# A change to a kernel

A Trainium2 kernel in raw Bass for eight cores. Each change is traced through the code before it is run; then its result is given, and at the end why.

## The inputs

From the reference program:

~~~python
D_MODEL = 1024
BATCH = 1
SEQ = 512
DEPTH = 2
N_EVEN = (DEPTH + 1) // 2
N_ODD = DEPTH // 2
D_FF = 2816
MIX_WIDTH = D_MODEL
ATTN_WIDTH = MIX_WIDTH // 2
DIFF_HEADS = 4
DIFF_HEAD_DIM = ATTN_WIDTH // (2 * DIFF_HEADS)
DIFF_V_DIM = 2 * DIFF_HEAD_DIM
POOL_WIDTH = MIX_WIDTH - ATTN_WIDTH
POOL_GROUPS = 4
POOL_GROUP_DIM = POOL_WIDTH // POOL_GROUPS
POOL_WINDOWS = (2, 4, 8, 16)
EVEN_IN = 3 * ATTN_WIDTH + POOL_WIDTH
CONV_WIDTH = 3
CONV_DIM = D_MODEL
Q_BLOCK = 128
EPS = 1e-6
kernel_name = "hybrid_diffattn_pool_shortconv_macaron"
_drawn_inputs = setup_inputs
def setup_inputs(seed: int = 0) -> dict:
    key = jax.random.key(seed)
    ks = iter(jax.random.split(key, 32))
    f32 = jnp.float32
    def nrm(shape, fan_in):
        return jax.random.normal(next(ks), shape, f32) * (fan_in ** -0.5)
    def gain(shape):
        return jnp.ones(shape, f32) + 0.05 * jax.random.normal(next(ks), shape, f32)
    return {
        "x": jax.random.normal(next(ks), (BATCH, SEQ, D_MODEL), f32),
        "ffn1_norm": gain((DEPTH, D_MODEL)),
        "ffn1_w_gate": nrm((DEPTH, D_MODEL, D_FF), D_MODEL),
        "ffn1_w_up": nrm((DEPTH, D_MODEL, D_FF), D_MODEL),
        "ffn1_w_down": nrm((DEPTH, D_FF, D_MODEL), D_FF),
        "ffn2_norm": gain((DEPTH, D_MODEL)),
        "ffn2_w_gate": nrm((DEPTH, D_MODEL, D_FF), D_MODEL),
        "ffn2_w_up": nrm((DEPTH, D_MODEL, D_FF), D_MODEL),
        "ffn2_w_down": nrm((DEPTH, D_FF, D_MODEL), D_FF),
        "mix_norm": gain((DEPTH, D_MODEL)),
        "even_w_in": nrm((N_EVEN, D_MODEL, EVEN_IN), D_MODEL),
        "even_w_out": nrm((N_EVEN, MIX_WIDTH, D_MODEL), MIX_WIDTH),
        "q_gain": gain((N_EVEN, DIFF_HEAD_DIM)),
        "k_gain": gain((N_EVEN, DIFF_HEAD_DIM)),
        "subln_gain": gain((N_EVEN, DIFF_V_DIM)),
        "lambda_q1": 0.1 * jax.random.normal(next(ks), (N_EVEN, DIFF_HEAD_DIM), f32),
        "lambda_k1": 0.1 * jax.random.normal(next(ks), (N_EVEN, DIFF_HEAD_DIM), f32),
        "lambda_q2": 0.1 * jax.random.normal(next(ks), (N_EVEN, DIFF_HEAD_DIM), f32),
        "lambda_k2": 0.1 * jax.random.normal(next(ks), (N_EVEN, DIFF_HEAD_DIM), f32),
        "w_pool": nrm((N_EVEN, POOL_GROUPS, POOL_GROUP_DIM, POOL_GROUP_DIM), POOL_GROUP_DIM),
        "pool_scale": gain((N_EVEN, POOL_WIDTH)),
        "odd_w_in": nrm((N_ODD, D_MODEL, 3 * CONV_DIM), D_MODEL),
        "conv_w": nrm((N_ODD, CONV_WIDTH, CONV_DIM), CONV_WIDTH),
        "odd_w_out": nrm((N_ODD, CONV_DIM, D_MODEL), CONV_DIM),
    }
def setup_inputs(seed=0):
    import zlib
    import numpy as np
    out = dict(_drawn_inputs(seed))
    spreads = {}
    factors = {'lambda_k2': 3.644}
    for name, (base, spread) in spreads.items():
        noise = np.random.default_rng([zlib.crc32(name.encode()), seed]).standard_normal(out[name].shape)
        drawn = base * np.exp(spread * noise) if base else spread * noise
        out[name] = __import__('jax').numpy.asarray(drawn.astype(out[name].dtype))
    for name, factor in factors.items():
        out[name] = (out[name] * factor).astype(out[name].dtype)
    return out
~~~

## The kernel

This version passes the check below. Parts that the changes do not touch are left out, as marked.

~~~python
from contextlib import ExitStack
import numpy as np
from concourse import mybir
F32 = mybir.dt.float32
F32R = mybir.dt.float32r
ALU = mybir.AluOpType
ACT = mybir.ActivationFunctionType
AX_X = mybir.AxisListType.X
CORES = 8
P = 128
D = 1024
T = 512
FF = 2816
NB = D // P
TB = T // P
FT = FF // P
GROUPS = (4, 3, 3, 3, 3, 3, 3)
HEADS = 4
HD = 64
WINDOWS = (2, 4, 8, 16)
CONV = 3
EPS = 1e-6
X_BLOCKS = (0, 1, 2, 4, 6, 8)
LAM_INIT = 0.8 - 0.6
MASKED = -1e30
OWN = T // CORES
ROWS = OWN + CONV - 1
POOL_ROWS = ROWS + max(WINDOWS) - 1
UNIT = 8 * P
CHUNK = 512
HALVES = D // CHUNK
HALF_NB = NB // 2
CHUNKS = [(c, min(CHUNK, FF - c)) for c in range(0, FF, CHUNK)]
RAW = 20
GX_SLOTS = 8
X_SLOTS = 2
EXTRA = GX_SLOTS + X_SLOTS
SPLIT = 4
MORE_SPLIT = 3
LAG = 2
LEAD = 3
PAIR_LEAD = 5
LAST_LEAD = 7
FFN_UNITS = 3 * D * FF // (P * UNIT)
U_GU = [3 * sum(GROUPS[:q]) for q in range(len(GROUPS))]
U_DOWN = [u + 2 * tiles for u, tiles in zip(U_GU, GROUPS)]
U_K = FFN_UNITS
U_Q = U_K + 4
U_V = U_Q + 4
U_U = U_V + 4
U_EVEN_OUT = U_U + 4
U_FFN = [U_EVEN_OUT + 8, U_EVEN_OUT + 8 + FFN_UNITS]
U_ODD = U_FFN[1] + FFN_UNITS
U_ODD_OUT = U_ODD + 24
U_FFN.append(U_ODD_OUT + 8)
ODD_ORDER = (("c", 0), ("h", 0), ("c", 1), ("h", 1), ("b", 0), ("b", 1))
ODD_END = {which: U_ODD + 4 * (i + 1) for i, which in enumerate(ODD_ORDER)}
ODD_END["c", 0] += 2
UNITS = U_FFN[2] + FFN_UNITS
FFN_GU = 2 * NB * FF // UNIT
FFN_DOWN = FFN_UNITS - FFN_GU
FIRST_EXTRA = U_U + RAW
BEFORE_X = 10
FIRST_MORE = U_EVEN_OUT + 4
MORE_OVER_H = 2
WHOLE = {U_EVEN_OUT, U_EVEN_OUT + 1}
WHOLE |= {U_FFN[2] + u for u in (1, 3, 4, 9, 17, 25, 33)}
N_NORMS = 6
COL_CONV = N_NORMS * NB
COL_PSCALE = COL_CONV + CONV * NB
COL_QGAIN = COL_PSCALE + HEADS
COL_KGAIN, COL_SUB, N_COLS = COL_QGAIN + 1, COL_QGAIN + 2, COL_QGAIN + 3
TURN_NORM = (2, 3, 4, 5)
FIRST_TILES = 2
FIRST_KS = ((0, 1), (2, 3), (4, 5), (6, 7))
WARM = 14
GATE_BANKS = (0, 2)
DOWN_BANKS = (4, 5, 6, 7)
SPREAD_BANK = 7
SUMS_AT, SPREAD_AT = 0, NB - 2
KV_BANK, Q_BANK, STAT_BANK, U_BANK = 0, 4, 5, 7
X_OWN_BANK = 6
KT_BANKS = (6, 7)
QT_BANK = 4
SCORE_BANK = 4
POOL_BANK = 7
WT_BANKS = (6, 6, 3, 3)
O_BANKS, OT_BANKS = (0, 2), (1, 3)
EVEN_OUT = ((0, 4), (0, 6), (1, 4), (0, 0), (1, 0), (0, 2), (1, 6), (1, 2))
PAIR_HEADS = 2
TURN_BANKS = (4, 5)
RES_BANKS = (6, 7)
ODD_BANKS = ((0, 1, 2), (6, 7, 3))
ZT_BANK, BT_BANK = 4, 5
FACTOR_BANK = 3
def tile_bank(t):
    return (*GATE_BANKS, DOWN_BANKS[0])[t] if t <= FIRST_TILES else GATE_BANKS[(t - FIRST_TILES - 1) % 2]
def tile_end(t, u, kinds):
    return u + kinds if t >= FIRST_TILES else len(FIRST_KS)
def down_order(tiles):
    early = range(len(DOWN_BANKS))
    return ([(m, k) for m in early for k in range(tiles - 1)] + [(m, tiles - 1) for m in early]
            + [(m, k) for m in range(len(DOWN_BANKS), NB) for k in range(tiles)])
def stream_plan():
    units = []
    def tile(name, layer, col):
        units.append([(name, layer, k, col, P) for k in range(NB)])
    def rows(name, layer, k, nk, col, width=CHUNK):
        units.append([(name, layer, k + j, col, width) for j in range(nk)])
    def chunk(name, layer, col, width=CHUNK, ks=(0, NB)):
        nk = UNIT // width
        for k in range(ks[0], ks[1], nk):
            rows(name, layer, k, nk, col, width)
    def ffn(which, layer):
        gate, up, down = (f"{which}_w_{kind}" for kind in ("gate", "up", "down"))
        for ks in ((0, HALF_NB), (HALF_NB, NB)):
            chunk(gate, layer, 0, CHUNK, ks)
            chunk(up, layer, 0, CHUNK, ks)
        for col, width in CHUNKS[1:]:
            chunk(gate, layer, col, width)
            chunk(up, layer, col, width)
        for n in range(HALVES):
            chunk(down, layer, n * CHUNK, CHUNK, (0, FT))
    def out_projection(name, order):
        for ks in order:
            for n in range(HALVES):
                chunk(name, 0, n * CHUNK, CHUNK, ks)
    for q, n in enumerate(GROUPS):
        first = sum(GROUPS[:q])
        if q == 0:
            for ks in FIRST_KS:
                units.append([(f"ffn1_w_{kind}", 0, k, t * P, P)
                              for k in ks for t in range(FIRST_TILES) for kind in ("gate", "up")])
        for t in range(max(first, FIRST_TILES), first + n):
            for kind in ("gate", "up"):
                tile(f"ffn1_w_{kind}", 0, t * P)
        tiles = [("ffn1_w_down", 0, first + k, m * P, P) for m, k in down_order(n)]
        for i in range(0, len(tiles), UNIT // P):
            units.append(tiles[i:i + UNIT // P])
    for col in (1, 0, 2, 3):
        chunk("even_w_in", 0, col * CHUNK)
    for n, k in EVEN_OUT:
        rows("even_w_out", 0, k, 2, n * CHUNK)
    ffn("ffn2", 0)
    ffn("ffn1", 1)
    for which, half in ODD_ORDER:
        col = "bch".index(which) * D + half * CHUNK
        if (which, half) == ("c", 0):
            for ks in ((0, HALF_NB), (HALF_NB, NB)):
                chunk("odd_w_in", 0, col, CHUNK, ks)
                chunk("odd_w_in", 0, col + D, CHUNK, ks)
        elif (which, half) != ("h", 0):
            chunk("odd_w_in", 0, col)
    out_projection("odd_w_out", ((0, HALF_NB), (HALF_NB, NB)))
    ffn("ffn2", 1)
    return units
def raw_slots():
    slots, uses, before = [], [], []
    last, count = {}, {}
    oldest = [u % RAW for u in sorted(range(FIRST_EXTRA, FIRST_EXTRA + RAW), key=lambda u: u + 3 * (u - RAW in WHOLE))]
    ring = []
    for i in range(GX_SLOTS // 2):
        ring += [RAW + 2 * i, RAW + 2 * i + 1, oldest[i]]
    ring += oldest[GX_SLOTS // 2:BEFORE_X] + [RAW + GX_SLOTS + i for i in range(X_SLOTS)] + oldest[BEFORE_X:]
    for u in range(UNITS):
        slot = u % RAW if u < FIRST_EXTRA else ring[(u - FIRST_EXTRA) % len(ring)]
        slots.append(slot)
        uses.append(count.get(slot, 0))
        before.append(last.get(slot))
        count[slot] = count.get(slot, 0) + 1
        last[slot] = u
    return slots, uses, before
def split_slots():
    slots, before, counts, last = [], [], [], {}
    count, first = 0, None
    for u in range(UNITS):
        if u in WHOLE:
            slots.append(None)
            before.append(None)
        else:
            if u < FIRST_MORE:
                slot = count % SPLIT
            else:
                first = count if first is None else first
                at = (count - first) % (SPLIT + MORE_SPLIT)
                slot = SPLIT + MORE_SPLIT - 1 - at if at < MORE_SPLIT else (first + at - MORE_SPLIT) % SPLIT
            slots.append(slot)
            before.append(last.get(slot))
            last[slot] = u
            count += 1
        counts.append(count)
    return slots, before, counts
def build(nc, x_in, stream, params, w_pool, lambdas, mask_in, windows_in, ident_in, pairs_in, halo_in, out):
    raw_slot, raw_use, slot_before = raw_slots()
    split_slot, split_before, split_count = split_slots()
    with ExitStack() as ctx:
        def sb(name, shape, dt=F32):
            return ctx.enter_context(nc.sbuf_tensor(name, shape, dt))
        def sem(name):
            return ctx.enter_context(nc.semaphore(name))
        with ExitStack() as later:
            def second_part(name, shape, dt=F32):
                return later.enter_context(nc.sbuf_tensor(name, shape, dt))
            raw_more = second_part("raw_more", [P, EXTRA, UNIT])
            split_more = second_part("split_more", [P, MORE_SPLIT, 2, UNIT], F32R)
        gx = sb("gx", [P, NB, 2, T], F32R)
        with ExitStack() as over_x:
            values = over_x.enter_context(nc.sbuf_tensor("values", [P, TB, T], F32))
            probs = over_x.enter_context(nc.sbuf_tensor("probs", [ROWS, 2, 2, T], F32))
        x = sb("x", [P, NB, T])
        with ExitStack() as over_h:
            def attention(name, shape):
                return over_h.enter_context(nc.sbuf_tensor(name, shape, F32))
            qk_tok = attention("qk_tok", [P, TB + 1, T])
            qk_square = attention("qk_square", [P, 2, T])
            qT = attention("qT", [P, HEADS, ROWS])
        h = sb("h", [P, GROUPS[0], 2, T], F32R)
        raw = sb("raw", [P, RAW, UNIT])
        whi = sb("whi", [P, SPLIT, UNIT], F32R)
        wlo = sb("wlo", [P, SPLIT, UNIT], F32R)
        with nc.sbuf_tensor("hs", [P, FT, 2, ROWS], F32R) as hs:
            pass
        with nc.sbuf_tensor("hs_pairs", [P, FT, 2, OWN], F32R) as hs_pairs:
            pass
        with nc.sbuf_tensor("kT", [P, HEADS, T], F32) as kT:
            pass
        R = sb("R", [P, T])
        acc = sb("acc", [P, T])
        gbuf = sb("gbuf", [P, T])
        ubuf = sb("ubuf", [P, T])
        squares = sb("squares", [P, 2, T])
        with nc.sbuf_tensor("gs_pairs", [P, NB, 2, OWN], F32R) as gs_pairs:
            pass
        with nc.sbuf_tensor("wT", [P, HEADS, TB, ROWS], F32) as wT:
            pass
        gs = sb("gs", [P, NB, 2, ROWS], F32R)
        with nc.sbuf_tensor("pool_w", [P, HEADS, P], F32) as pool_w:
            pass
        ys = sb("ys", [P, NB, 2, ROWS], F32R)
        g32 = sb("g32", [P, NB, ROWS])
        x_tok = sb("x_tok", [ROWS, D])
        with ExitStack() as over_tok:
            over_tok.enter_context(nc.sbuf_tensor("other_tok", [P, 3, CHUNK], F32))
            gx_own = over_tok.enter_context(nc.sbuf_tensor("gx_own", [P, NB, 2, POOL_ROWS], F32R))
        act_tok = sb("act_tok", [P, 2, CHUNK])
        hid_tok = sb("hid_tok", [P, 2, CHUNK])
        square_tok = sb("square_tok", [P, 2, CHUNK])
        u_tok = hid_tok[0:POOL_ROWS, 0, :]
        mask = act_tok[0:ROWS, 0, :]
        windows = act_tok[0:POOL_ROWS, 1, 0:HEADS * ROWS].rearrange("p (a n) -> p a n", n=ROWS)
        pairs = sb("pairs", [P, OWN])
        repeat = sb("repeat", [OWN, P])
        ident = sb("ident", [P, P])
        ones = sb("ones", [P, P])
        halo = sb("halo", [P, 1])
        cols = sb("cols", [P, N_COLS])
        ms4, Rc = (sb(n, [P, TB]) for n in ("ms4", "Rc"))
        qk_ss, qk_ms, qk_rs = (sb(n, [P, TB + 1, 2 * HEADS]) for n in ("qk_ss", "qk_ms", "qk_rs"))
        o_ss, o_ms, o_rs = (sb(n, [ROWS, HEADS]) for n in ("o_ss", "o_ms", "o_rs"))
        ss, ms1, R2 = (sb(n, [ROWS, w]) for n, w in (("ss", 2), ("ms1", 1), ("R2", 1)))
        R2_pairs = sb("R2_pairs", [P, 1])
        warm = sb("warm", [P, 1])
        minus_half = sb("minus_half", [P, 2 * HEADS])
        mx, nbias, sums, rec = (sb(n, [ROWS, 2, 2]) for n in ("mx", "nbias", "sums", "rec"))
        lam_rows = sb("lam_rows", [ROWS, 4, HD])
        lam_prod = sb("lam_prod", [ROWS, 2, HD])
        lam_sum = sb("lam_sum", [ROWS, 2])
        lam_exp = sb("lam_exp", [ROWS, 2])
        lam_pair = sb("lam_pair", [ROWS, 2])
        sub_gain = sb("sub_gain", [P, 1])
        zb = sb("zb", [P, HALVES, HALF_NB, ROWS])
        ps = ctx.enter_context(nc.psum_tensor("ps", [P, 8, T], F32))
        raw_in = [sem(f"raw_in{i}") for i in range(RAW + EXTRA)]
        x_in_done = [sem(f"x_in{i}") for i in range(len(X_BLOCKS) - 1)]
        first_half, hi_first, lo_first = (sem(n) for n in ("first_half", "hi_first", "lo_first"))
        cols_in, consts_in, stored = (sem(n) for n in ("cols_in", "consts_in", "stored"))
        (consts, hi_done, lo_done, w_used, xhi_done, sq_done, acc_zero, sq_added, gx_ready,
         norm_spread, norm_ms, norm_root, norm_diagonal, norm_ps, norm_ready, gate_scaled, up_scaled,
         silu_done, h_new, hhi_done,
         h_ready, down_ps, x_new, gx_own_ready, kv_ps) = (sem(n) for n in (
             "consts hi_done lo_done w_used xhi_done sq_done acc_zero sq_added gx_ready "
             "norm_spread norm_ms norm_root norm_diagonal norm_ps norm_ready gate_scaled up_scaled "
             "silu_done h_new hhi_done "
             "h_ready down_ps x_new gx_own_ready kv_ps").split())
        (lam_sum_ready, lam_exp_ready, norm_stats, rc_ms, rc_ready, qk_squared, qk_summed, qk_factors,
         qk_normed, x_own_ps, x_own_ready, u_taken, kT_ps, kT_ready, qT_ps, qT_ready, v_ready,
         scores_ready, bias_ready, exp_done, probs_ready, wT_ps, wT_ready, o_ps, o_squared, o_summed, o_factors,
         o_normed, oT_ps, y_hi, y_ready, pooled_ps, pooled_ready, pool_ps, pool_scaled, pool_hi,
         pool_ready) = (sem(n) for n in (
             "lam_sum_ready lam_exp_ready norm_stats rc_ms rc_ready qk_squared qk_summed qk_factors "
             "qk_normed x_own_ps x_own_ready u_taken kT_ps kT_ready qT_ps qT_ready v_ready "
             "scores_ready bias_ready exp_done probs_ready wT_ps wT_ready o_ps o_squared o_summed o_factors "
             "o_normed oT_ps y_hi y_ready pooled_ps pooled_ready pool_ps pool_scaled pool_hi "
             "pool_ready").split())
        (tok_new, tok_squared, tok_norm, xT_ps, g32_new, ghi_done, gs_ready, tok_silu,
         hid_new, hidT_ps, hs_hi, hs_ready, c_taken, z_new, b_taken, zT_ps, bT_ps, z_taken, conv_new, conv_hi,
         conv_ready, factor_ps, factor_ready, pair_gate, pair_up, pair_ps, pair_silu, pair_new, pair_hi,
         pair_ready, pair_low, step, pool_step) = (sem(n) for n in (
             "tok_new tok_squared tok_norm xT_ps g32_new ghi_done gs_ready tok_silu "
             "hid_new hidT_ps hs_hi hs_ready c_taken z_new b_taken zT_ps bT_ps z_taken conv_new conv_hi "
             "conv_ready factor_ps factor_ready pair_gate pair_up pair_ps pair_silu pair_new pair_hi "
             "pair_ready pair_low step pool_step").split())
        def raw_unit(u):
            slot = raw_slot[u]
            return raw[:, slot, :] if slot < RAW else raw_more[:, slot - RAW, :]
        def split_unit(u):
            slot = split_slot[u]
            if slot < SPLIT:
                return whi[:, slot, :], wlo[:, slot, :]
            return split_more[:, slot - SPLIT, 0, :], split_more[:, slot - SPLIT, 1, :]
        def splittable(u, used):
            return u < UNITS and (split_before[u] is None or split_before[u] < used)
        def down_last(q, m):
            i = down_order(GROUPS[q]).index((m, GROUPS[q] - 1))
            return U_DOWN[q] + i // (UNIT // P), i % (UNIT // P) == UNIT // P - 1
        def down_count(q, m):
            blocks = [(g, b) for g in range(q + 1) for b in range(NB) if g < q or b <= m]
            return sum(not down_last(g, b)[1] for g, b in blocks)
        def hidden_count(f, c):
            return len(CHUNKS) * f + c + 1
        def up_end(f, c):
            return U_FFN[f] + sum(2 * NB * width // UNIT for _, width in CHUNKS[:c + 1])
        def gate_end(f, c):
            return up_end(f, c) - (NB * CHUNKS[c][1] // UNIT if c else HALF_NB * CHUNK // UNIT)
        def turn_end(s, n):
            if s in (0, 3):
                return (U_EVEN_OUT, U_ODD_OUT)[s // 3] + 6 + 2 * n
            return U_FFN[{1: 0, 2: 1, 4: 2}[s]] + FFN_GU + (n + 1) * FFN_DOWN // HALVES
        def xT(n):
            return ps[:, TURN_BANKS[n], 0:HALF_NB * ROWS].rearrange("p (k n) -> p k n", n=ROWS)
        def spread(columns, width):
            return columns.unsqueeze(2).to_broadcast([P, columns.shape[1], width])
        block = ctx.enter_context(nc.Block())
        @block.sync
        def _(sp):
            def load(u):
                if slot_before[u] in WHOLE:
                    sp.wait_ge(w_used, slot_before[u] + 1)
                elif slot_before[u] is not None:
                    sp.wait_ge(lo_done, split_count[slot_before[u]])
                elif RAW <= raw_slot[u] < RAW + GX_SLOTS:
                    sp.wait_ge(w_used, U_V + (raw_slot[u] - RAW) // 2 + 1)
                elif raw_slot[u] == RAW + GX_SLOTS:
                    sp.wait_ge(o_ps, HEADS)
                sp.dma_start(raw_unit(u), stream[u]).then_inc(raw_in[raw_slot[u]], 16)
            def x_blocks(i):
                own = slice(X_BLOCKS[i], X_BLOCKS[i + 1])
                sp.dma_start(x[:, own, :], x_in[:, own, :]).then_inc(x_in_done[i], 16)
            sp.dma_start(raw_unit(0)[:, 0:CHUNK], stream[0, :, 0:CHUNK]).then_inc(first_half, 16)
            sp.dma_start(raw_unit(0)[:, CHUNK:], stream[0, :, CHUNK:]).then_inc(raw_in[raw_slot[0]], 16)
            x_blocks(1)
            for u in range(1, len(FIRST_KS)):
                load(u)
                x_blocks(u + 1)
            for dst, src in ((lam_rows[:, :, :], lambdas), (ident[:, :], ident_in), (mask, mask_in),
                             (windows, windows_in), (pool_w[:, :, :], w_pool), (halo[:, :], halo_in),
                             (pairs[:, :], pairs_in[:, 0:OWN]), (repeat[:, :], pairs_in[0:OWN, OWN:])):
                sp.dma_start(dst, src).then_inc(consts_in, 16)
            for u in range(4, UNITS):
                load(u)
            for n in range(HALVES):
                sp.wait_ge(tok_new, 2 * 4 + n + 1)
                sp.dma_start(out[:, n * CHUNK:(n + 1) * CHUNK],
                             x_tok[0:OWN, n * CHUNK:(n + 1) * CHUNK]).then_inc(stored, 16)
            sp.wait_ge(stored, 16 * HALVES)
        N_CONSTS = 8 * 16
        @block.gpsimd
        def _(pool):
            pool.memset(ones[:, :], 1.0).then_inc(consts, 1)
            pool.memset(minus_half[:, :], -0.5).then_inc(consts, 1)
            pool.wait_ge(consts, 2)
            for r in range(2):
                if r:
                    pool.wait_ge(norm_ms, 1)
                    pool.tensor_tensor(Rc[:, :], ms4[:, :], minus_half[:, 0:TB], ALU.pow).then_inc(norm_root, 1)
                pool.memset(acc[:, :], 0.0).then_inc(acc_zero, 1)
                pool.wait_ge(acc_zero, r + 1)
                for m in range(NB):
                    pool.wait_ge(sq_done, NB * r + m + 1)
                    pool.tensor_tensor(acc[:, :], acc[:, :], squares[:, m % 2, :],
                                       ALU.add).then_inc(sq_added, 1)
                    pool.wait_ge(sq_added, NB * r + m + 1)
            steps = [0]
            def then(instruction):
                steps[0] += 1
                instruction.then_inc(pool_step, 1)
                pool.wait_ge(pool_step, steps[0])
            def inverse_root(r, mean, total, count, power):
                then(pool.tensor_scalar(mean, total, 1.0 / count, EPS, ALU.mult, ALU.add))
                return pool.tensor_tensor(r, mean, power, ALU.pow)
            pool.wait_ge(rc_ms, 1)
            pool.tensor_tensor(Rc[:, :], ms4[:, :], minus_half[:, 0:TB], ALU.pow).then_inc(rc_ready, 1)
            for i in range(TB + 1):
                rows = P if i < TB else ROWS
                pool.wait_ge(qk_summed, i + 1)
                inverse_root(qk_rs[0:rows, i, :], qk_ms[0:rows, i, :], qk_ss[0:rows, i, :], HD,
                             minus_half[0:rows, :]).then_inc(qk_factors, 1)
            for i in range(HEADS // PAIR_HEADS):
                own = slice(i * PAIR_HEADS, (i + 1) * PAIR_HEADS)
                pool.wait_ge(o_summed, i + 1)
                inverse_root(o_rs[:, own], o_ms[:, own], o_ss[:, own], P,
                             minus_half[0:ROWS, 0:PAIR_HEADS]).then_inc(o_factors, 1)
            for s in range(len(TURN_NORM)):
                pool.wait_ge(tok_squared, 2 * s + 2)
                then(pool.tensor_tensor(ms1[:, :], ss[:, 0:1], ss[:, 1:2], ALU.add))
                inverse_root(R2[:, :], ms1[:, :], ms1[:, :], D, minus_half[0:ROWS, 0:1]).then_inc(tok_norm, 1)
        @block.tensor
        def _(pe):
            def wait_unit(u):
                if u in WHOLE:
                    pe.wait_ge(raw_in[raw_slot[u]], 16 * (raw_use[u] + 1))
                else:
                    pe.wait_ge(lo_done, split_count[u])
            def whole_product(dst, k, rows, u, i, width, begin, end):
                return pe.matmul(dst, g32[:, k, 0:rows], raw_unit(u)[:, i * width:(i + 1) * width], start=begin, stop=end)
            def tile_product(dst, u, i, moving_hi, moving_lo, begin, end):
                hi, lo = (w[:, i * P:(i + 1) * P] for w in split_unit(u))
                pe.matmul(dst, hi, moving_hi, start=begin, stop=False)
                pe.matmul(dst, hi, moving_lo, start=False, stop=False)
                return pe.matmul(dst, lo, moving_hi, start=False, stop=end)
            def row_product(dst, tokens_hi, tokens_lo, u, i, width, begin, end):
                hi, lo = (w[:, i * width:(i + 1) * width] for w in split_unit(u))
                pe.matmul(dst, tokens_hi, hi, start=begin, stop=False)
                pe.matmul(dst, tokens_hi, lo, start=False, stop=False)
                return pe.matmul(dst, tokens_lo, hi, start=False, stop=end)
            def pair_units(bank, tokens, u, ks, n_k, width=CHUNK):
                per_unit = UNIT // width
                dst = ps[:, bank, 0:width]
                for j, k in enumerate(range(*ks)):
                    if j % per_unit == 0:
                        wait_unit(u)
                    if u in WHOLE:
                        done = whole_product(ps[0:OWN, bank, 0:width], k, OWN, u, j % per_unit, width, False, False)
                    else:
                        hi, lo = (w[:, j % per_unit * width:(j % per_unit + 1) * width] for w in split_unit(u))
                        both = tokens[:, k, :, :].rearrange("p a n -> p (a n)")
                        pe.matmul(dst, both, hi, start=k == 0, stop=False)
                        done = pe.matmul(dst, both, lo, start=False, stop=k == n_k - 1)
                    if j % per_unit == per_unit - 1:
                        done.then_inc(w_used, 1)
                        u += 1
                return u
            def row_units(bank, tokens, u, ks, n_k, width=CHUNK, rows=ROWS, first_k=0, last_k=None):
                per_unit = UNIT // width
                last_k = n_k - 1 if last_k is None else last_k
                for j, k in enumerate(range(*ks)):
                    if j % per_unit == 0:
                        wait_unit(u)
                    dst, begin, end = ps[0:rows, bank, 0:width], k == first_k, k == last_k
                    if u in WHOLE:
                        done = whole_product(dst, k, rows, u, j % per_unit, width, begin, end)
                    else:
                        done = row_product(dst, tokens[:, k, 0, 0:rows], tokens[:, k, 1, 0:rows], u, j % per_unit,
                                           width, begin, end)
                    if j % per_unit == per_unit - 1:
                        done.then_inc(w_used, 1)
                        u += 1
                return u
            def square_sums(bank, signal):
                for tb in range(TB):
                    done = pe.matmul(ps[:, bank, tb:tb + 1], acc[:, tb * P:(tb + 1) * P], ones[:, 0:1],
                                     start=True, stop=True)
                done.then_inc(signal, 1)
            def first_tiles():
                banks = [tile_bank(t) + kind for t in range(FIRST_TILES) for kind in range(2)]
                hi, lo = split_unit(0)
                pe.wait_ge(hi_first, 1)
                pe.wait_ge(xhi_done, 1)
                for i, bank in enumerate(banks):
                    pe.matmul(ps[:, bank, :], hi[:, i * P:(i + 1) * P], gx[:, 0, 0, :], start=True, stop=False)
                pe.wait_ge(gx_ready, 1)
                for i, bank in enumerate(banks):
                    pe.matmul(ps[:, bank, :], hi[:, i * P:(i + 1) * P], gx[:, 0, 1, :], start=False, stop=False)
                pe.wait_ge(lo_first, 1)
                for i, bank in enumerate(banks):
                    pe.matmul(ps[:, bank, :], lo[:, i * P:(i + 1) * P], gx[:, 0, 0, :], start=False, stop=False)
                for u, ks in enumerate(FIRST_KS):
                    wait_unit(u)
                    for k in ks[u == 0:]:
                        pe.wait_ge(gx_ready, k + 1)
                        for i, bank in enumerate(banks):
                            done = tile_product(ps[:, bank, :], u, k % 2 * len(banks) + i,
                                                gx[:, k, 0, :], gx[:, k, 1, :], False, k == NB - 1)
                    done.then_inc(w_used, 1)
            def spread_norm(k):
                if k == SUMS_AT:
                    pe.wait_ge(sq_added, NB)
                    square_sums(SPREAD_BANK, norm_spread)
                elif k == SPREAD_AT:
                    pe.wait_ge(norm_diagonal, 1)
                    pe.matmul(ps[:, SPREAD_BANK, :], ones[:, :], gbuf[:, :], start=True, stop=True).then_inc(norm_ps, 1)
            def gate_up(t, u):
                if t > FIRST_TILES:
                    pe.wait_ge(up_scaled, t - 1 if t > FIRST_TILES + 2 else t - FIRST_TILES)
                for kind in range(2):
                    wait_unit(u + kind)
                    for k in range(NB):
                        if t == FIRST_TILES and kind == 0:
                            spread_norm(k)
                        done = tile_product(ps[:, tile_bank(t) + kind, :], u + kind, k,
                                            gx[:, k, 0, :], gx[:, k, 1, :], k == 0, k == NB - 1)
                    done.then_inc(w_used, 1)
            def down(q, u0):
                tiles, per_unit = GROUPS[q], UNIT // P
                if q == 0:
                    pe.wait_ge(up_scaled, FIRST_TILES + 1)
                for i, (m, k) in enumerate(down_order(tiles)):
                    tile = NB * q + m
                    if k == 0 and tile >= len(DOWN_BANKS):
                        pe.wait_ge(x_new, tile - len(DOWN_BANKS) + 1)
                    if i % per_unit == 0:
                        wait_unit(u0 + i // per_unit)
                    if m == 0:
                        pe.wait_ge(h_ready, sum(GROUPS[:q]) + k + 1)
                    done = tile_product(ps[:, DOWN_BANKS[tile % len(DOWN_BANKS)], :], u0 + i // per_unit, i % per_unit,
                                        h[:, k, 0, :], h[:, k, 1, :], k == 0, k == tiles - 1)
                    if i % per_unit == per_unit - 1:
                        done.then_inc(w_used, 1)
                    elif k == tiles - 1:
                        done.then_inc(down_ps, 1)
            pe.wait_ge(consts, 1)
            for _ in range(WARM):
                pe.matmul(ps[:, SPREAD_BANK, 0:P], ones[:, :], ones[:, :], start=True, stop=True)
            first_tiles()
            for q, tiles in enumerate(GROUPS):
                for t in range(tiles):
                    if q or t >= FIRST_TILES:
                        gate_up(sum(GROUPS[:q]) + t, U_GU[q] + 2 * t)
                down(q, U_DOWN[q])
            def all_tokens(u0, j):
                wait_unit(u0 + j)
                ks = (2 * j, 2 * j + 1)
                if j < NB // 2 - 1:
                    order = [(k, tb) for k in ks for tb in range(TB)]
                else:
                    order = [(k, tb) for tb in range(TB) for k in ks]
                pe.wait_ge(gx_ready, NB + ks[1] + 1)
                for k, tb in order:
                    own = slice(tb * P, (tb + 1) * P)
                    done = row_product(ps[:, KV_BANK + tb, :], gx[:, k, 0, own], gx[:, k, 1, own],
                                       u0 + j, k - ks[0], CHUNK, k == 0, k == NB - 1)
                    if k == NB - 1 and tb < TB - 1:
                        done.then_inc(kv_ps, 1)
                done.then_inc(w_used, 1)
            pe.wait_ge(up_scaled, FT)
# ... lines 546 to 560 left out
            def scores(hd):
                if hd:
                    pe.wait_ge(exp_done, hd)
                for c in range(2):
                    part = slice(c * HD, (c + 1) * HD)
                    done = pe.matmul(ps[0:ROWS, SCORE_BANK + c, :], qT[part, hd, :], kT[part, hd, :],
                                     start=True, stop=True)
                done.then_inc(scores_ready, 1)
            def transpose_weights(hd):
                pe.wait_ge(probs_ready, hd + 1)
                if hd:
                    pe.wait_ge(wT_ready, hd)
                for kb in range(TB):
                    done = pe.transpose(ps[:, WT_BANKS[hd], kb * ROWS:(kb + 1) * ROWS],
                                        probs[:, hd % 2, 0, kb * P:(kb + 1) * P], ident[0:ROWS, 0:ROWS])
                done.then_inc(wT_ps, 1)
            def weigh_values(hd):
                pe.wait_ge(wT_ready, hd + 1)
                for kb in range(TB):
                    done = pe.matmul(ps[0:ROWS, O_BANKS[hd // PAIR_HEADS], hd * P:(hd + 1) * P], wT[:, hd, kb, :],
                                     values[:, kb, hd * P:(hd + 1) * P], start=kb == 0, stop=kb == TB - 1)
                done.then_inc(o_ps, 1)
# ... lines 583 to 592 left out
            for hd in range(HEADS):
                done = pe.transpose(ps[:, QT_BANK, hd * ROWS:(hd + 1) * ROWS],
                                    qk_tok[0:ROWS, TB, hd * P:(hd + 1) * P], ident[0:ROWS, 0:ROWS])
            done.then_inc(qT_ps, 1)
            all_tokens(U_V, 1)
            pe.wait_ge(kT_ready, TB)
# ... lines 599 to 624 left out
            def transpose_tokens(s, n):
                pe.wait_ge(tok_new, 2 * s + n + 1)
                for j in range(HALF_NB):
                    at = n * CHUNK + j * P
                    done = pe.transpose(ps[:, TURN_BANKS[n], j * ROWS:(j + 1) * ROWS], x_tok[:, at:at + P],
                                        ident[0:ROWS, 0:ROWS])
                done.then_inc(xT_ps, 1)
# ... lines 632 to 708 left out
            def transpose_heads(i):
                pe.wait_ge(o_normed, i + 1)
                for hd in range(i * PAIR_HEADS, (i + 1) * PAIR_HEADS):
                    done = pe.transpose(ps[:, OT_BANKS[i], hd * ROWS:(hd + 1) * ROWS],
                                        act_tok[0:ROWS, 0, hd * P:(hd + 1) * P], ident[0:ROWS, 0:ROWS])
                done.then_inc(oT_ps, 1)
# ... lines 715 to 733 left out
            def transpose_conv(half, bank, src, ready, done_sem):
                pe.wait_ge(ready, half + 1)
                for j in range(HALF_NB):
                    done = pe.transpose(ps[:, bank, j * ROWS:(j + 1) * ROWS],
                                        src[0:ROWS, half, j * P:(j + 1) * P], ident[0:ROWS, 0:ROWS])
                done.then_inc(done_sem, 1)
# ... lines 740 to 763 left out
        def _(act):
            rounded = [0]
            def ahead(used, before=UNITS):
                while rounded[0] < before and splittable(rounded[0], used):
                    u = rounded[0]
                    rounded[0] += 1
                    if u in WHOLE:
                        continue
                    act.wait_ge(raw_in[raw_slot[u]], 16 * (raw_use[u] + 1))
                    if split_before[u] is not None:
                        act.wait_ge(w_used, split_before[u] + 1)
                    act.activation(split_unit(u)[0], raw_unit(u), ACT.Copy).then_inc(hi_done, 1)
            def gain(norm, m):
                return cols[:, NB * norm + m:NB * norm + m + 1]
            def first_gx(m):
                if m in X_BLOCKS:
                    act.wait_ge(x_in_done[X_BLOCKS.index(m)], 16)
                act.activation(gx[:, m, 0, :], x[:, m, :], ACT.Copy, scale=gain(0, m)).then_inc(xhi_done, 1)
            def first_square(m):
                if m >= 2:
                    act.wait_ge(sq_added, m - 1)
                act.activation(squares[:, m % 2, :], x[:, m, :], ACT.Square).then_inc(sq_done, 1)
# ... lines 786 to 792 left out
            first_gx(0)
            act.wait_ge(raw_in[raw_slot[0]], 16)
            act.activation(split_unit(0)[0][:, CHUNK:], raw_unit(0)[:, CHUNK:], ACT.Copy).then_inc(hi_done, 1)
            rounded[0] = 1
# ... lines 797 to 808 left out
            def hidden(t, slot, u):
                ahead(tile_end(t, u, 1))
                act.wait_ge(gate_scaled, t + 1)
                act.activation(gbuf[:, :], gbuf[:, :], ACT.Silu).then_inc(silu_done, 1)
                ahead(tile_end(t, u, 2))
                act.wait_ge(h_new, t + 1)
                act.activation(h[:, slot, 0, :], ubuf[:, :], ACT.Copy).then_inc(hhi_done, 1)
# ... lines 816 to 831 left out
            def take_qk(i, rows, bank, tb):
                factor = Rc[0:rows, tb:tb + 1]
                act.activation(qk_tok[0:rows, i, :], ps[0:rows, bank, :], ACT.Copy, scale=factor)
                if i >= 2:
                    act.wait_ge(qk_summed, i - 1)
                act.activation(qk_square[0:rows, i % 2, :], ps[0:rows, bank, :], ACT.Square,
                               scale=factor).then_inc(qk_squared, 1)
# ... lines 839 to 854 left out
            for tb in range(TB):
                act.wait_ge(kT_ps, tb + 1)
                act.activation(kT[:, :, tb * P:(tb + 1) * P],
                               ps[:, KT_BANKS[tb % 2], :].rearrange("p (a n) -> p a n", n=P), ACT.Copy,
                               scale=cols[:, COL_KGAIN:COL_KGAIN + 1]).then_inc(kT_ready, 1)
            act.wait_ge(qT_ps, 1)
            act.activation(qT[:, :, :], ps[:, QT_BANK, 0:HEADS * ROWS].rearrange("p (a n) -> p a n", n=ROWS),
                           ACT.Copy, scale=cols[:, COL_QGAIN:COL_QGAIN + 1]).then_inc(qT_ready, 1)
# ... lines 863 to 872 left out
            def take_weights(hd):
                act.wait_ge(wT_ps, hd + 1)
                act.activation(wT[:, hd, :, :],
                               ps[:, WT_BANKS[hd], 0:TB * ROWS].rearrange("p (a n) -> p a n", n=ROWS),
                               ACT.Copy).then_inc(wT_ready, 1)
            def take_heads(i):
                part = slice(i * PAIR_HEADS * P, (i + 1) * PAIR_HEADS * P)
                act.wait_ge(o_ps, (i + 1) * PAIR_HEADS)
                act.activation(act_tok[0:ROWS, 0, part], ps[0:ROWS, O_BANKS[i], part], ACT.Copy)
                act.activation(square_tok[0:ROWS, 0, part], ps[0:ROWS, O_BANKS[i], part],
                               ACT.Square).then_inc(o_squared, 1)
            def round_heads(i):
                act.wait_ge(oT_ps, i + 1)
                act.activation(ys[:, i * PAIR_HEADS:(i + 1) * PAIR_HEADS, 0, :],
                               ps[:, OT_BANKS[i], i * PAIR_HEADS * ROWS:(i + 1) * PAIR_HEADS * ROWS]
                               .rearrange("p (a n) -> p a n", n=ROWS), ACT.Copy, scale=sub_gain[:, 0:1]).then_inc(y_hi, 1)
# ... lines 889 to 925 left out
            def square_half(s, n):
                act.wait_ge(tok_new, 2 * s + n + 1)
                act.activation(square_tok[0:ROWS, n, :], x_tok[:, n * CHUNK:(n + 1) * CHUNK], ACT.Square,
                               accum_out=ss[:, n:n + 1]).then_inc(tok_squared, 1)
            def round_half(s, n):
                act.wait_ge(g32_new, 2 * s + n + 1)
                blocks = slice(n * HALF_NB, (n + 1) * HALF_NB)
                dst, rows = (gs_pairs, OWN) if s == 3 else (gs, ROWS)
                act.activation(dst[:, blocks, 0, :], g32[:, blocks, 0:rows], ACT.Copy).then_inc(ghi_done, 1)
# ... lines 935 to 944 left out
            def take_hidden(f, c):
                act.wait_ge(hidT_ps, hidden_count(f, c))
                tiles = CHUNKS[c][1] // P
                act.activation(hs[:, 4 * c:4 * c + tiles, 0, :],
                               ps[:, TURN_BANKS[c % 2], 0:tiles * ROWS].rearrange("p (a n) -> p a n", n=ROWS),
                               ACT.Copy).then_inc(hs_hi, 1)
# ... lines 951 to 964 left out
            def by_channel(kind, c):
                return ps[:, TURN_BANKS[c % 2], kind * CHUNK // 2:kind * CHUNK // 2 + CHUNKS[c][1] // 2]
            def last_ffn():
                def silu(c):
                    act.wait_ge(pair_ps, c + 1)
                    if c >= 2:
                        act.wait_ge(pair_new, c - 1)
                    act.activation(square_tok[:, 0, c % 2 * CHUNK // 2:c % 2 * CHUNK // 2 + CHUNKS[c][1] // 2],
                                   by_channel(0, c), ACT.Silu).then_inc(pair_silu, 1)
                def round_pairs(c):
                    tiles = CHUNKS[c][1] // P
                    act.wait_ge(pair_new, c + 1)
                    act.activation(hs_pairs[:, 4 * c:4 * c + tiles, 0, :],
                                   square_tok[:, 1, c % 2 * CHUNK // 2:c % 2 * CHUNK // 2 + CHUNKS[c][1] // 2]
                                   .rearrange("p (a n) -> p a n", n=OWN), ACT.Copy).then_inc(pair_hi, 1)
# ... lines 980 to 1012 left out
            def round_conv(half):
                act.wait_ge(conv_new, half + 1)
                act.activation(ys[:, half * HALF_NB:(half + 1) * HALF_NB, 0, 0:OWN],
                               g32[:, half * HALF_NB:(half + 1) * HALF_NB, 0:OWN], ACT.Copy).then_inc(conv_hi, 1)
            def take_c(half, end):
                ahead(end - LAG)
                act.wait_ge(w_used, end)
                act.wait_ge(tok_norm, 3)
                act.activation(act_tok[0:ROWS, half, :], ps[0:ROWS, ODD_BANKS[half][0], :], ACT.Copy,
                               scale=R2[:, 0:1]).then_inc(c_taken, 1)
            def take_b(half, end):
                ahead(end - LAG)
                act.wait_ge(w_used, end)
                act.activation(square_tok[0:ROWS, half, :], ps[0:ROWS, ODD_BANKS[half][2], :], ACT.Copy,
                               scale=R2[:, 0:1]).then_inc(b_taken, 1)
            def take_z(half):
                zT = ps[:, ZT_BANK, 0:HALF_NB * ROWS].rearrange("p (k n) -> p k n", n=ROWS)
                act.wait_ge(zT_ps, half + 1)
                act.activation(zb[:, half, :, CONV - 1:], zT[:, :, 0:OWN], ACT.Copy)
                act.activation(zb[:, half, :, 0:CONV - 1], zT[:, :, OWN:ROWS], ACT.Copy,
                               scale=halo[:, 0:1]).then_inc(z_taken, 1)
# ... lines 1034 to 1048 left out
        def _(dve):
            steps = [0]
            def then(instruction):
                steps[0] += 1
                instruction.then_inc(step, 1)
                dve.wait_ge(step, steps[0])
            rest = [0]
            def ahead(used, before=UNITS):
                while rest[0] < before and splittable(rest[0], used):
                    rest_of_unit()
            def rest_of_unit():
                u = rest[0]
                rest[0] += 1
                if u not in WHOLE:
                    hi, lo = split_unit(u)
                    dve.wait_ge(hi_done, split_count[u])
                    dve.tensor_tensor(lo, raw_unit(u), hi, ALU.subtract).then_inc(lo_done, 1)
            def lead(end):
                ahead(end - LAG, end + LEAD)
            def rest_of_gx(r, m):
                dve.wait_ge(xhi_done, NB * r + m + 1)
                dve.scalar_tensor_tensor(gx[:, m, 1, :], x[:, m, :], cols[:, NB * r + m:NB * r + m + 1],
                                         gx[:, m, 0, :], ALU.mult, ALU.subtract).then_inc(gx_ready, 1)
            def rest_of_first(part, rounded, split):
                dve.wait_ge(rounded, 1)
                dve.tensor_tensor(split_unit(0)[1][:, part], raw_unit(0)[:, part], split_unit(0)[0][:, part],
                                  ALU.subtract).then_inc(split, 1)
            rest_of_gx(0, 0)
            rest_of_first(slice(0, CHUNK), hi_first, lo_first)
            rest_of_first(slice(CHUNK, UNIT), hi_done, lo_done)
            rest[0] = 1
            rest_of_gx(0, 1)
# ... lines 1081 to 1139 left out
            def sum_qk(i, rows):
                dve.wait_ge(qk_squared, i + 1)
                dve.reduce_sum(qk_ss[0:rows, i, :],
                               qk_square[0:rows, i % 2, :].rearrange("p (a n) -> p a n", n=HD),
                               AX_X).then_inc(qk_summed, 1)
            def norm_qk(i, rows):
                by_head = qk_tok[0:rows, i, :].rearrange("p (a n) -> p a n", n=HD)
                dve.wait_ge(qk_factors, i + 1)
                dve.tensor_tensor(by_head, by_head,
                                  qk_rs[0:rows, i, :].unsqueeze(2).to_broadcast([rows, 2 * HEADS, HD]),
                                  ALU.mult).then_inc(qk_normed, 1)
# ... lines 1151 to 1164 left out
            def row_maxima(hd):
                pair = ps[0:ROWS, SCORE_BANK:SCORE_BANK + 2, :]
                dve.wait_ge(scores_ready, hd + 1)
                then(dve.tensor_tensor(pair, pair, mask.unsqueeze(1).to_broadcast([ROWS, 2, T]), ALU.add))
                then(dve.reduce_max(mx[:, hd % 2, :], pair, AX_X))
                dve.tensor_scalar(nbias[:, hd % 2, :], mx[:, hd % 2, :], -HD ** -0.5, None,
                                  ALU.mult).then_inc(bias_ready, 1)
            def combine(hd):
                dve.wait_ge(exp_done, hd + 1)
                then(dve.reciprocal(rec[:, hd % 2, :], sums[:, hd % 2, :]))
                then(dve.tensor_tensor(rec[:, hd % 2, :], rec[:, hd % 2, :], lam_pair[:, :], ALU.mult))
                then(dve.tensor_scalar(probs[:, hd % 2, 1, :], probs[:, hd % 2, 1, :], rec[:, hd % 2, 1:2], None,
                                       ALU.mult))
                dve.scalar_tensor_tensor(probs[:, hd % 2, 0, :], probs[:, hd % 2, 0, :], rec[:, hd % 2, 0:1],
                                         probs[:, hd % 2, 1, :], ALU.mult, ALU.add).then_inc(probs_ready, 1)
            def sum_heads(i):
                part = slice(i * PAIR_HEADS * P, (i + 1) * PAIR_HEADS * P)
                dve.wait_ge(o_squared, i + 1)
                dve.reduce_sum(o_ss[:, i * PAIR_HEADS:(i + 1) * PAIR_HEADS],
                               square_tok[0:ROWS, 0, part].rearrange("p (a n) -> p a n", n=P),
                               AX_X).then_inc(o_summed, 1)
            def norm_heads(i):
                part = slice(i * PAIR_HEADS * P, (i + 1) * PAIR_HEADS * P)
                by_head = act_tok[0:ROWS, 0, part].rearrange("p (a n) -> p a n", n=P)
                dve.wait_ge(o_factors, i + 1)
                dve.tensor_tensor(by_head, by_head, o_rs[:, i * PAIR_HEADS:(i + 1) * PAIR_HEADS].unsqueeze(2)
                                  .to_broadcast([ROWS, PAIR_HEADS, P]), ALU.mult).then_inc(o_normed, 1)
            def rest_of_heads(i):
                own = slice(i * PAIR_HEADS, (i + 1) * PAIR_HEADS)
                dve.wait_ge(y_hi, i + 1)
                dve.scalar_tensor_tensor(ys[:, own, 1, :],
                                         ps[:, OT_BANKS[i], i * PAIR_HEADS * ROWS:(i + 1) * PAIR_HEADS * ROWS]
                                         .rearrange("p (a n) -> p a n", n=ROWS), sub_gain[:, 0:1],
                                         ys[:, own, 0, :], ALU.mult, ALU.subtract).then_inc(y_ready, 1)
# ... lines 1199 to 1232 left out
            def residual(s, n, coefficient):
                lead(turn_end(s, n))
                dve.wait_ge(w_used, turn_end(s, n))
                if s == 0:
                    dve.wait_ge(x_own_ready, 2)
                half = slice(n * CHUNK, (n + 1) * CHUNK)
                dve.scalar_tensor_tensor(x_tok[:, half], ps[0:ROWS, RES_BANKS[n], :], coefficient, x_tok[:, half],
                                         ALU.mult, ALU.add).then_inc(tok_new, 1)
# ... lines 1241 to 1251 left out
            def turn(s, transposed, next_u, coefficient):
                residual(s, 0, coefficient)
                lead(transposed)
                split_half(s, 0)
                residual(s, 1, coefficient)
                ahead(next_u, next_u + 6)
                split_half(s, 1)
                ahead(next_u + 1)
            def split_hidden(f, c):
                tiles = CHUNKS[c][1] // P
                dve.wait_ge(hs_hi, hidden_count(f, c))
                dve.tensor_tensor(hs[:, 4 * c:4 * c + tiles, 1, :],
                                  ps[:, TURN_BANKS[c % 2], 0:tiles * ROWS].rearrange("p (a n) -> p a n", n=ROWS),
                                  hs[:, 4 * c:4 * c + tiles, 0, :], ALU.subtract).then_inc(hs_ready, 1)
# ... lines 1266 to 1284 left out
                def multiply(c):
                    part = slice(c % 2 * CHUNK // 2, c % 2 * CHUNK // 2 + CHUNKS[c][1] // 2)
                    dve.wait_ge(pair_silu, c + 1)
                    dve.tensor_tensor(square_tok[:, 1, part],
                                      ps[:, TURN_BANKS[c % 2], CHUNK // 2:CHUNK // 2 + CHUNKS[c][1] // 2],
                                      square_tok[:, 0, part], ALU.mult).then_inc(pair_new, 1)
                def rest_of_pairs(c):
                    part = slice(c % 2 * CHUNK // 2, c % 2 * CHUNK // 2 + CHUNKS[c][1] // 2)
                    tiles = CHUNKS[c][1] // P
                    dve.wait_ge(pair_new, c + 1)
                    dve.wait_ge(pair_hi, c + 1)
                    dve.tensor_tensor(hs_pairs[:, 4 * c:4 * c + tiles, 1, :],
                                      square_tok[:, 1, part].rearrange("p (a n) -> p a n", n=OWN),
                                      hs_pairs[:, 4 * c:4 * c + tiles, 0, :], ALU.subtract).then_inc(pair_ready, 1)
# ... lines 1299 to 1319 left out
            def gate_h(half, end):
                lead(end)
                dve.wait_ge(w_used, end)
                dve.wait_ge(tok_norm, 3)
                dve.wait_ge(c_taken, half + 1)
                dve.scalar_tensor_tensor(hid_tok[0:ROWS, half, :], ps[0:ROWS, ODD_BANKS[half][1], :], R2[:, 0:1],
                                         act_tok[0:ROWS, half, :], ALU.mult, ALU.mult).then_inc(z_new, 1)
            def convolve(half):
                total = g32[:, half * HALF_NB:(half + 1) * HALF_NB, 0:OWN]
                def tap(j):
                    at = COL_CONV + NB * j + half * HALF_NB
                    return spread(cols[:, at:at + HALF_NB], OWN)
                def conv_term(j):
                    return squares[:, j - 1, 0:HALF_NB * OWN].rearrange("p (k n) -> p k n", n=OWN)
# ... lines 1334 to 1362 left out
def token_order(core):
    start = core * OWN
    near = list(range(OWN)) + list(range(OWN - ROWS, 0)) + list(range(OWN - POOL_ROWS, OWN - ROWS))
    near = [(start + t) % T for t in near]
    return near + [t for t in range(T) if t not in near]
def lay_out(w):
    w = {name: np.asarray(a) for name, a in w.items()}
    stream = np.empty((UNITS, P, UNIT), np.float32)
    for u, blocks in enumerate(stream_plan()):
        at = 0
# ... lines 1373 to 1379 left out
    rows += [np.tile(w[name][0], 2)[None] for name in ("q_gain", "k_gain")] + [w["subln_gain"]]
    lambdas = np.stack([w[name][0] for name in ("lambda_q1", "lambda_q2", "lambda_k1", "lambda_k2")])
    shared = {
# ... lines 1383 to 1385 left out
        "lambdas": np.ascontiguousarray(np.tile(lambdas[None], (ROWS, 1, 1))),
        "ident_in": np.eye(P, dtype=np.float32),
        "pairs_in": np.ascontiguousarray(np.concatenate(
            [np.tile(np.eye(OWN, dtype=np.float32), (2, 1)), np.tile(np.eye(OWN, dtype=np.float32), (2, 2))], 1)),
    }
    by_core = []
    for core in range(CORES):
# ... lines 1393 to 1408 left out
_INS = ["x_in", "stream", "params", "w_pool", "lambdas", "mask_in", "windows_in", "ident_in", "pairs_in",
        "halo_in"]
def kernel(**inputs):
# ... lines 1412 to 1415 left out
    args = [nc.dram_tensor(name, by_core[0][name].shape, F32, kind="ExternalInput").ap() for name in _INS]
    out = nc.dram_tensor("out", (OWN, D), F32, kind="ExternalOutput").ap()
# ... lines 1418 to 1421 left out
~~~

## The check

Each version is built for the chip and then run in the instruction-level simulator with its race detector on. The run must end, and the outputs must be finite and agree with the reference within bounds. A version can fail by a data race, a semaphore race, a deadlock, NaN or inf, wrong values, a read of memory that it has not written, or a refusal by the build. The simulator fills memory that was never written with NaN and refuses most reads of bytes that still belong to an earlier tile.

## Change 1, to the kernel above

~~~diff
--- before.py
+++ after.py
@@ -33,10 +33,11 @@
 CHUNKS = [(c, min(CHUNK, FF - c)) for c in range(0, FF, CHUNK)]
 RAW = 20
 GX_SLOTS = 8
-X_SLOTS = 2
-EXTRA = GX_SLOTS + X_SLOTS
+X_SLOTS = 4
+QK_SLOTS = 2
+EXTRA = GX_SLOTS + X_SLOTS + QK_SLOTS
 SPLIT = 4
-MORE_SPLIT = 3
+MORE_SPLIT = 1
 LAG = 2
 LEAD = 3
 PAIR_LEAD = 5
@@ -158,7 +159,7 @@
     slots, uses, before = [], [], []
     last, count = {}, {}
     oldest = [u % RAW for u in sorted(range(FIRST_EXTRA, FIRST_EXTRA + RAW), key=lambda u: u + 3 * (u - RAW in WHOLE))]
-    ring = []
+    ring = [RAW + GX_SLOTS + X_SLOTS + i for i in range(QK_SLOTS)]
     for i in range(GX_SLOTS // 2):
         ring += [RAW + 2 * i, RAW + 2 * i + 1, oldest[i]]
     ring += oldest[GX_SLOTS // 2:BEFORE_X] + [RAW + GX_SLOTS + i for i in range(X_SLOTS)] + oldest[BEFORE_X:]
@@ -202,6 +203,7 @@
             def second_part(name, shape, dt=F32):
                 return later.enter_context(nc.sbuf_tensor(name, shape, dt))
             raw_more = second_part("raw_more", [P, EXTRA, UNIT])
+            second_part("qk_gap", [P, UNIT])
             split_more = second_part("split_more", [P, MORE_SPLIT, 2, UNIT], F32R)
         gx = sb("gx", [P, NB, 2, T], F32R)
         with ExitStack() as over_x:
@@ -340,8 +342,10 @@
                     sp.wait_ge(lo_done, split_count[slot_before[u]])
                 elif RAW <= raw_slot[u] < RAW + GX_SLOTS:
                     sp.wait_ge(w_used, U_V + (raw_slot[u] - RAW) // 2 + 1)
-                elif raw_slot[u] == RAW + GX_SLOTS:
+                elif RAW + GX_SLOTS <= raw_slot[u] < RAW + GX_SLOTS + X_SLOTS:
                     sp.wait_ge(o_ps, HEADS)
+                elif raw_slot[u] >= RAW + GX_SLOTS + X_SLOTS:
+                    sp.wait_ge(qT_ps, 1)
                 sp.dma_start(raw_unit(u), stream[u]).then_inc(raw_in[raw_slot[u]], 16)
             def x_blocks(i):
                 own = slice(X_BLOCKS[i], X_BLOCKS[i + 1])
~~~

### Trace

1. The hunks in order.
   - Constants: `X_SLOTS` goes from 2 to 4, `QK_SLOTS = 2` is new, `EXTRA` goes from 10 to 14, and `MORE_SPLIT` from 3 to 1. These set the shapes of `raw_more` and `split_more`, the number of `raw_in` semaphores, and the slot arithmetic.
   - `raw_slots`: the ring now starts with the two slots 32 and 33.
   - `build`: a tensor `qk_gap` [P, UNIT] is allocated between `raw_more` and `split_more`.
   - `load`: slots 28 to 31 wait `o_ps >= HEADS`; slots 32 and 33 wait `qT_ps >= 1`.

2. Constants of the stream. `FFN_UNITS` = 3·1024·2816/(128·1024) = 66. So `U_K` = 66, `U_Q` = 70, `U_V` = 74, `U_U` = 78, `U_EVEN_OUT` = 82, `U_FFN[0]` = 90, `FIRST_EXTRA` = 98 and `FIRST_MORE` = 86. Units 82 and 83 are in `WHOLE`. `UNIT` is 1024 elements, 4 KiB per partition in fp32 or fp32r.

3. The ring. `oldest` sorts units 98 to 117, with 102 and 103 pushed back by 3. It begins 18, 19, 0, 1, 4, 2, 5, 3, 6, 7. The ring is 32, 33, then (20, 21, 18), (22, 23, 19), (24, 25, 0), (26, 27, 1), then 4, 2, 5, 3, 6, 7, then 28 to 31, then 8 to 17: 34 slots, each once. Unit 98 takes slot 32, unit 99 slot 33, unit 100 slot 20, unit 106 slot 24, unit 107 slot 25, unit 108 slot 0. `raw_in` has RAW + EXTRA = 34 semaphores, so index 33 exists.

4. Addresses of the overlay, per partition. `later` closes before `gx` is allocated, so `raw_more` and its neighbours share bytes with what follows. Measured from the start of `gx`:
   - `gx`: 8·2·512·4 = 32 KiB, at 0 to 32.
   - `values` 8 KiB at 32 to 40 and `probs` 8 KiB at 40 to 48; `x` 16 KiB at 32 to 48.
   - `qk_tok` 10 KiB at 48 to 58, `qk_square` 4 KiB at 58 to 62, `qT` 4·66·4 = 1056 B from 62; `h` 4·2·512·4 = 16 KiB at 48 to 64.
   - `raw`: 20 slots of 4 KiB from 64; slot 0 is 64 to 68.

   Before the change the second part was 10·4 + 3·8 = 64 KiB, which ended exactly where `raw` begins.

5. The second part after the change. `raw_more` is 14·4 = 56 KiB, at 0 to 56. `qk_gap` is 4 KiB, at 56 to 60. `split_more` is 1·2·4 = 8 KiB, at 60 to 68. In bytes: 57344 + 4096 + 8192 = 69632, against 65536 where `raw` starts. Hence `split_more[:, 0, 0, :]` is 60 to 64, and `split_more[:, 0, 1, :]` is 64 to 68, precisely `raw[:, 0, :]`. Does anything keep the two uses of those bytes apart?

6. Who uses split slot 4. In `split_slots`, unit 86 is the first past `FIRST_MORE`, with count 84 = `first`. `at` = 0 < 1 gives slot 4 + 1 - 1 - 0 = 4. Units 87 to 90 have `at` 1 to 4 and take slots (84 + 0..3) % 4 = 0 to 3. The period is 5, so slot 4 also gets units 91, 96, 101 and 106. For each, `split_unit` returns `split_more[:, 0, 1, :]` as `lo`; VectorE writes it in `dve.tensor_tensor(lo, raw_unit(u), hi, ALU.subtract)`, and TensorE reads it as a matmul operand until `w_used` passes the unit.

7. Who uses raw slot 0. Up to unit 97 the slot is u % 20, so units 0, 20, 40, 60 and 80 use it; then unit 108. Unit 80's split on the same VectorE queue comes before unit 86's, since `rest[0]` rises by one. Unit 108's load has `slot_before` = 80, which is not in `WHOLE`, so its wait is `sp.wait_ge(lo_done, split_count[slot_before[u]])`, that is `lo_done` at 80's count, 81. The `lo` of unit 86 raises `lo_done` to 85, so this wait says nothing about it.

8. Do earlier waits on the SP queue cover it by accident? Load 98 waits `qT_ps >= 1`. Loads 100 to 107 in slots 20 to 25 wait `w_used >= 75`, 76 and 77; those in recycled slots 18 and 19 (units 102 and 105) wait for `lo_done` of units 78 and 79. All eight preceding `raw_more` waits therefore top out at `w_used` 77. Using `lo` of unit 86 on TensorE finishes only at `w_used` 87. So the DMA of unit 108 may be issued before, during or after VectorE's write of unit 86's `lo` and TensorE's read of it. No printed wait orders either pair.

9. The later trips. `ahead` on VectorE splits unit 91 once `split_before` = 86 is used, then 96, 101 and 106. All of them precede unit 108 in the queue, and each writes `raw[:, 0, :]`. If unit 108's DMA lands early, those subtractions destroy its raw data before unit 108 is rounded; if late, it overwrites live `lo` halves that TensorE is reading. Correct data would need the load to land after unit 106's last matmul, and nothing waits for that. The Trainium skill's overview says engines are independent and that unsynchronised access to the same memory is a hazard; its DMA page says that DMA engines do not wait on semaphores and that any semaphore wait happens on the issuing sequencer before dispatch. The suspicion stands: this is an unordered write against a write and a read.

10. The new X slots. Slots 28 to 31 occupy 32 to 48, over `values` and `probs`. `o_ps >= 4` follows the last `weigh_values`, whose matmuls read `values`; that function waits `wT_ready`, which follows `wT_ps` after the transposes that read `probs`. TensorE completes matmuls in order by the skill's TensorE page. The loads to all four slots are safe there.

11. The QK slots. Slots 32 and 33 are 48 to 56, which is `qk_tok[:, 0:4, :]`. `qT_ps` comes from the transposes of `qk_tok[..., TB, ...]`; the transposes of the other four blocks would have to precede it on TensorE, and the deciding lines (583 to 592) are left out. `qk_tok[:, TB, :]` itself is 56 to 58, under the gap, so the load does not touch it. The `hi` of unit 86 now lies at 60 to 64, over the second half of `qk_square` and `qT`; the ScalarE `ahead` calls that bound this are left out, so it is not judged.

12. Build limits. `qk_gap` raises only the temporary peak of `later`, 68 KiB, far below what `raw` already reaches at 64 + 80 = 144 KiB. No operand shape changes in kind, and the split slice stays [P, UNIT] in fp32r. No refusal is indicated. The waits still progress: `qT_ps` needs units before 98, whose loads are already issued ahead of load 98, so no cycle appears.

13. Weighing. The 4 KiB spill of `split_more` into `raw` slot 0 follows from constants alone. It produces a conflict between the SP load of unit 108 and VectorE and TensorE accesses to the low half of units 86 to 106, with no ordering wait. Corrupted weights would also follow, but a race detector meets the unordered accesses first. The forecast is a data race.

Verdict before the run: it fails with a data race (chance of passing: 4 in 100).

### Result

The version failed with a data race.

~~~text
RaceCondition: Single-core race (core 0)
WRITE(split_more) without proper synchronization with prior op WRITE(raw) that updates raw_in0 to 96, but this WRITE only waited on raw_in0 >= 80. The prior op is SDMA packets on HWDGE queue of SP (qSPDynamicHW) engines 0,1,2,3,4,5,6,7,8,9,10,11,12,13,14,15 (#121 on engine 0).
Prior Instruction I-262 :  SP DMACopy wait:S[lo_done]>=81 out=[dt.float32@raw_set:[[20480, 128], [1, 1024]]] in=[dt.float32@stream_set+14155776:[[1024, 128], [1, 1024]]] queue=qSPDynamicHW mode=Copy oob_is_err=True cce_op=AluOpType.bypass single_packet=False ant_dge_precooked=True  update:S[raw_in0]+=16
Current Instruction I-6813 : DVE TensorTensor wait:S[hi_done]>=85 out=[dt.float32r@split_more_set+1024:[[2048, 128], [1, 1024]]] in=[dt.float32@raw_set+6144:[[20480, 128], [1, 1024]], dt.float32r@split_more_set:[[2048, 128], [1, 1024]]] op=AluOpType.subtract  update:S[lo_done]++1
~~~

## Trying a fix

Steps 5 to 8 found this: `I-262` is unit 108's load (`raw_in0` to 96, `lo_done` 81); `I-6813` writes unit 86's `lo`. `qk_gap` pushes it onto `raw[:, 0, :]`. Without that tensor, `split_more` must end at 64 KiB, exactly where `raw` starts.

~~~diff
--- before.py
+++ after.py
@@ -204,5 +204,4 @@
                 return later.enter_context(nc.sbuf_tensor(name, shape, dt))
             raw_more = second_part("raw_more", [P, EXTRA, UNIT])
-            second_part("qk_gap", [P, UNIT])
             split_more = second_part("split_more", [P, MORE_SPLIT, 2, UNIT], F32R)
         gx = sb("gx", [P, NB, 2, T], F32R)
~~~

The second part becomes 56 + 8 = 64 KiB and stops where `raw` starts. Unit 86's halves sit at 56 to 64 KiB, exactly its place in the passing version, and its split has the same slot conditions. The new slots 32 and 33 stay over `qk_tok`; the wait on `kT_ready` after `qT_ps` implies the key transposes came earlier. Five split slots instead of seven could starve a left-out caller of `ahead`, which is the main remaining risk. Chance of passing: 84 in 100.

The patched version passed the check.

The pass confirms that no unordered access is left in the simulator and that five split slots did not starve any caller of `ahead`; the patched version was not run on a chip. The patch cures the overlap at its origin and adds no wait. It gives up only the spacer `qk_gap`: the 14 slots of `raw_more`, the new waits and the smaller `MORE_SPLIT` stay. The code shows no second place to mend.

## Why change 1 failed

The rule is that two accesses to the same bytes, at least one of them a write, need an order between them. Here they were two writes and nothing gave one; the missing order comes from the message, the overlap from the code. Before the change, `raw_more` and `split_more` took 40 + 24 KiB and ended exactly where `raw` begins, so their layout was the protection.

A chip could be harmed too. The Trainium skill's overview calls such unsynchronised access a real hazard.

The trace in hindsight. The forecast was right. Steps 5 to 8 decided it: the byte totals, split slot 4 for unit 86, raw slot 0 for unit 108, and a wait on `lo_done` that does not reach unit 86. Only one phrase is loose: step 8's "All eight" `raw_more` waits on `w_used` are six, since loads 98 and 99 wait for `qT_ps`; the conclusion stands.

Step 11 left the order of the `qT_ps` signal and the bound on the early `hi` open, on left-out lines. The patched version keeps slots 32 and 33 at 48 to 56 KiB, so the simulator found no fault in them. Its `hi` lies at 56 to 60 KiB and its `lo` at 60 to 64. The trace named no second fault, and the patched run showed none.

To carry over. When tensors are overlaid on others by closing an allocation scope early, add up the overlay in bytes after each added or resized tensor and compare it with the start of the next buffer not meant to be shared; then look for what orders the users of any bytes beyond it.
